# A change to a kernel

A Trainium2 kernel in raw Bass. Each change is traced through the code before it is run; then its result is given, and at the end why.

## The inputs

From the reference program:

~~~python
D_MODEL = 1024
BATCH = 1
SEQ = 256
DEPTH = 2
D_MIX = D_MODEL
D_FF = 2816
NSA_HEADS = 8
NSA_KV_GROUPS = 2
NSA_HEAD_DIM = 64
NSA_GROUP_SIZE = NSA_HEADS // NSA_KV_GROUPS
NSA_OUT = NSA_HEADS * NSA_HEAD_DIM
NSA_KV_DIM = NSA_KV_GROUPS * NSA_HEAD_DIM
CMP_BLOCK = 32
CMP_STRIDE = 16
SLC_BLOCK = 64
SLC_TOPK = 8
WINDOW = 512
Q_BLOCK = 128
POOL_WINDOWS = (2, 4, 8, 16)
POOL_GROUPS = 4
POOL_GROUP_DIM = 64
POOL_DIM = POOL_GROUPS * POOL_GROUP_DIM
GLA_HEADS = 4
GLA_KEY_DIM = 32
GLA_VAL_DIM = 64
GLA_GATE_RANK = 16
GLA_TAU = 16.0
GLA_CHUNK = 64
GLA_QK = GLA_HEADS * GLA_KEY_DIM
GLA_OUT = GLA_HEADS * GLA_VAL_DIM
IN_SPLITS = (NSA_OUT, NSA_KV_DIM, NSA_KV_DIM, NSA_KV_DIM, NSA_KV_DIM, NSA_KV_DIM, NSA_KV_DIM,
             3 * NSA_HEADS, POOL_DIM, GLA_QK, GLA_QK, GLA_OUT, GLA_GATE_RANK, GLA_OUT)
D_IN = NSA_OUT + 6 * NSA_KV_DIM + 3 * NSA_HEADS + POOL_DIM + 2 * GLA_QK + 2 * GLA_OUT + GLA_GATE_RANK
ALPHA = (2.0 * DEPTH) ** 0.25
LN_EPS = 1e-5
def setup_inputs(seed=0):
    out = dict(first_inputs(seed))
    for name, value in second_inputs(seed + 1).items():
        if name != "x":
            out[name + "_2"] = value
    return out
def setup_inputs(seed=0):
    import zlib
    import numpy as np
    out = dict(_drawn_inputs(seed))
    spreads = {}
    factors = {'gla_ba': 4.08, 'gla_norm_g': 3.192}
    for name, (base, spread) in spreads.items():
        noise = np.random.default_rng([zlib.crc32(name.encode()), seed]).standard_normal(out[name].shape)
        drawn = base * np.exp(spread * noise) if base else spread * noise
        out[name] = __import__('jax').numpy.asarray(drawn.astype(out[name].dtype))
    for name, factor in factors.items():
        out[name] = (out[name] * factor).astype(out[name].dtype)
    return out
~~~

## The kernel

This version passes the check below. Parts that the changes do not touch are left out, as marked.

~~~python
from contextlib import ExitStack
import math
import concourse.bass as bass
from concourse import mybir
F32 = mybir.dt.float32
F32R = mybir.dt.float32r
BF16 = mybir.dt.bfloat16
ALU = mybir.AluOpType
ACT = mybir.ActivationFunctionType
AX = mybir.AxisListType
P = 128
D = 1024
KT = D // P
SEQ = 256
TT = SEQ // P
# ... lines 16 to 19 left out
RMS_EPS = 1e-6
# ... lines 21 to 24 left out
CW = 256
# ... lines 26 to 36 left out
        self.sem, self.per = ctx.enter_context(nc.semaphore(name)), per
    def count(self, turn, k):
        assert 0 <= k < self.per
        return turn * self.per + k + 1
class Chain:
    def __init__(self, eng, sem):
        self.eng, self.sem, self.n = eng, sem, 0
    def mark(self, ins):
        self.n += 1
        ins.then_inc(self.sem, 1)
        return self.n
    def wait(self, n=None):
        self.eng.wait_ge(self.sem, self.n if n is None else n)
    def link(self, ins):
        self.mark(ins)
        self.wait()
# ... lines 53 to 173 left out
def two_block_model(nc, w, out, upto="all", debug=None, stop_after=None):
# ... lines 175 to 184 left out
    def sb(name, shape, dt=F32):
        return ctx.enter_context(nc.sbuf_tensor(name, shape, dt))
    def signal(name, per):
        return Signal(ctx, nc, name, per)
    def semaphore(name):
# ... lines 190 to 194 left out
    aT_hi = sb("aT_hi", [P, KT, SEQ], F32R)
    aT_lo = sb("aT_lo", [P, KT, SEQ], F32R)
# ... lines 197 to 199 left out
    NW = 10
    ws = [sb(f"ws{k}", [P, 2048]) for k in range(NW)]
    consts = sb("consts", [P, N_CONST])
    zrow = sb("zrow", [1, 512], BF16)
    ones = sb("ones", [P, 1])
    small = sb("small", [P, 640])
    ps = ctx.enter_context(nc.psum_tensor("ps", [P, 8, 512], F32))
    c_at = {name: slice(a, b) for name, (a, b) in CONST_AT.items()}
    ident = consts[:, c_at["ident"]]
# ... lines 209 to 226 left out
    turned = signal("turned_by_pe", 2 * TT)
    aT_hi_set = signal("aT_hi_set", 2 * TT)
    aT_lo_set = signal("aT_lo_set", 2 * TT)
    act_chain = semaphore("act_chain")
    dve_chain = semaphore("dve_chain")
# ... lines 232 to 255 left out
    def load_chunk(sp, n):
        if n >= RAW:
            sp.wait_ge(lo_ready, n - RAW + 1)
        for piece in plan[n]:
            if piece[0] == "half":
                _, g, r, src = piece
                dst = raw[64 * g:64 * g + 64, n % RAW, r * D:(r + 1) * D]
            else:
                dst, src = slot_view(raw, n, piece), piece[3]
# ... lines 265 to 278 left out
    def product(pe, dst, l_hi, l_lo, r_hi, r_lo, start, stop):
# ... lines 280 to 284 left out
    def features_product(pe, n, bank, turn=0, tiles=2, xpass=None):
# ... lines 286 to 294 left out
    def tokens_product(pe, n, bank, width=CW):
# ... lines 296 to 344 left out
        features_product(pe, n0, 4, xpass=xpass)
# ... lines 346 to 385 left out
    def hidden_vector(dve, n, hid, buf, bank, gate, turn=0, step=0, war=True):
# ... lines 387 to 414 left out
    def ffn_sync(sp, l, j):
# ... lines 416 to 420 left out
        with sp.Fori(0, (FF_STEPS - 1) // 2) as it:
            for b in range(2):
                n = n0 + 2 + 3 * b
                for q, m in ((0, wg), (1, wu)):
                    wait_slot(sp, n + q, it)
                    src = m[:, bass.ds((1 + b) * CW + it * (2 * CW), CW)].rearrange("(k p) c -> p k c", p=P)
                    sp.dma_start(slot_view(raw, n + q, plan[n + q][0]), src).then_inc(raw_landed[(n + q) % RAW], 16)
                wait_slot(sp, n + 2, it)
                src = wd[bass.ds(b * CW + it * (2 * CW), CW), :].rearrange("(r p) c -> p r c", p=P)
# ... lines 430 to 436 left out
        features_product(pe, n0, 4, xpass=xpass)
# ... lines 438 to 489 left out
    def mlp_sync(sp, i):
# ... lines 491 to 493 left out
        with sp.Fori(0, (MLP_STEPS - 1) // 3) as it:
            for b in range(3):
                n = n0 + 1 + 2 * b
                wait_slot(sp, n, it)
                src = w1[:, bass.ds((1 + b) * CW + it * (3 * CW), CW)].rearrange("(k p) c -> p k c", p=P)
                sp.dma_start(slot_view(raw, n, plan[n][0]), src).then_inc(raw_landed[n % RAW], 16)
                wait_slot(sp, n + 1, it)
                src = w2[bass.ds(b * CW + it * (3 * CW), CW), :].rearrange("(r p) c -> p r c", p=P)
                sp.dma_start(slot_view(raw, n + 1, plan[n + 1][0]), src).then_inc(raw_landed[(n + 1) % RAW], 16)
        load_chunk(sp, n0 + 2 * MLP_STEPS - 1)
    def turn_tensor(pe, xpass, src, ready, scaled=False):
# ... lines 505 to 531 stand in the diff
    stats = small[:, 0:24].rearrange("p (t a b) -> p t a b", a=2, b=6)
    mv = small[:, 24:28].rearrange("p (t a) -> p t a", a=2)
    ve = small[:, 28:30]
    rstd = small[:, 30:32]
    mhalf = small[:, 34:66]
    eps_d = small[:, 32:33]
    def norm_vector(dve, q, scale, n_last):
        ch = Chain(dve, dve_chain)
        ch.n = dve_steps[0]
        for t in range(TT):
# ... lines 542 to 546 left out
            ch.wait(m)
            ch.link(nc.vector.bn_aggr(mv[:, t, :], stats[:, t, :, :].rearrange("p a b -> p (a b)")))
            nc.vector.tensor_scalar(ve[:, t:t + 1], mv[:, t, 1:2], LN_EPS / ALPHA ** 2, None, ALU.add).then_inc(ln_var.sem, 1)
# ... lines 550 to 729 left out
            nc.tensor.matmul(ps[:, 4, s], la[:, s], consts[:, c_at["upto"]], start=True, stop=True)
            last = nc.tensor.matmul(ps[:, 4, SEQ + t * P:SEQ + (t + 1) * P], consts[:, c_at["after"]], la[:, s],
                                    start=True, stop=True)
# ... lines 733 to 837 left out
        ch = Chain(act, act_chain)
        ch.n = act_steps[0]
        act.wait_ge(la_pre.sem, la_pre.count(l, 0))
        ch.link(nc.scalar.activation(absz, ps[:, 3, 0:SEQ], ACT.Abs))
        ch.link(nc.scalar.activation(absz, absz, ACT.Exp, scale=-1.0))
# ... lines 843 to 880 left out
    def mix_vector(dve, l):
        n0 = start["mix", l]
        ch = Chain(dve, dve_chain)
        ch.n = dve_steps[0]
        for m in range(11):
# ... lines 886 to 888 left out
            if m in (2, 3):
# ... lines 890 to 892 left out
                for r in range(2):
                    rows = slice(64 * r, 64 * r + 64)
                    src = window_view(ps[rows, m, :], r)
# ... lines 896 to 974 left out
        def peaks(e):
# ... lines 976 to 980 left out
            src = [ps[:, b0, 0:P], ps[:, b0, P:384], ps[:, b0 + 1, 0:P], ps[:, b0 + 1, P:384],
# ... lines 982 to 1022 left out
    M = ws[9].rearrange("p (t c) -> p t c", c=D)
    junk = ws[1].rearrange("p (t c) -> p t c", c=D)
    pre_g = ws[7][:, 0:D]
    diag = ws[7][:, D:D + 2 * P].rearrange("p (t s) -> p t s", t=TT)
# ... lines 1027 to 1044 left out
    def prenorm_scalar(act, q):
        for t in range(TT):
            wait_x(act, q, t)
            nc.scalar.activation(junk[:, t, :], x[:, t, :], ACT.Square, accum_out=ss2[:, t:t + 1]).then_inc(pre_sq.sem, 1)
# ... lines 1049 to 1052 left out
        nc.vector.scalar_tensor_tensor(out=H[:, t, :], in0=x[:, t, :], scalar=ROOT_D, in1=pre_g, op0=ALU.mult, op1=ALU.mult)
    def token_factors(dve, q, t):
        dve.wait_ge(pre_rs.sem, pre_rs.count(q, t))
# ... lines 1056 to 1062 stand in the diff
    def prenorm_pool(pool, q):
        for t in range(TT):
            pool.wait_ge(pre_sq.sem, pre_sq.count(q, t))
            nc.gpsimd.tensor_tensor(ve2[:, t:t + 1], ss2[:, t:t + 1], eps_d, ALU.add).then_inc(pool_chain, 1)
            pool_steps[0] += 1
            pool.wait_ge(pool_chain, pool_steps[0])
            nc.gpsimd.tensor_tensor(rs2[:, t:t + 1], ve2[:, t:t + 1], mhalf[:, 0:1], ALU.pow).then_inc(pre_rs.sem, 1)
# ... lines 1070 to 1077 left out
        ch = Chain(dve, dve_chain)
        ch.n = dve_steps[0]
# ... lines 1080 to 1106 left out
    def addnorm_pool(pool, a):
        if a:
            pool.wait_ge(add_done.sem, add_done.count(a - 1, TT - 1))
        pool.dma_start(gb[:, 1, :], w["norm_g_2"][a // 2, 1 + 2 * (a % 2):2 + 2 * (a % 2), :].to_broadcast([P, D])).then_inc(add_gain.sem, 16)
        if a + 1 < 2 * DEPTH_2:
            load_pre_gain(pool, a + 1)
        for t in range(TT):
            pool.wait_ge(add_var.sem, add_var.count(a, t))
            nc.gpsimd.tensor_tensor(rs3[:, t:t + 1], ve3[:, t:t + 1], mhalf[:, 0:1], ALU.pow).then_inc(add_rs.sem, 1)
    add_last = []
    for i in range(DEPTH_2):
        add_last += [start["out", i] + 3, start["mlp", i] + 2 * MLP_STEPS - 1]
# ... lines 1119 to 1160 stand in the diff
    def loader(pool):
        def load(dst, src):
            pool.dma_start(dst, src).then_inc(m_landed, 16)
# ... lines 1164 to 1170 left out
    def mixer_tensor(pe, i, xpass, xpass_out):
        wait_turned(pe, xpass)
# ... lines 1173 to 1175 left out
        ch = Chain(act, act_chain)
        ch.n = act_steps[0]
# ... lines 1178 to 1181 left out
        ch = Chain(dve, dve_chain)
        ch.n = dve_steps[0]
# ... lines 1184 to 1189 left out
    og = ws[5].rearrange("p (t c) -> p t c", c=D)
# ... lines 1191 to 1208 left out
    taken = signal("values_taken", HN)
# ... lines 1210 to 1214 left out
    def mlstm_tensor(pe, i):
# ... lines 1216 to 1238 left out
        def scores(h):
# ... lines 1240 to 1245 left out
            for t in range(TT):
                last = nc.tensor.matmul(ps[:, 2 + b, t * P:(t + 1) * P], cgate[:, t, h:h + 1].to_broadcast([P, P]),
                                        ident, start=True, stop=True)
# ... lines 1249 to 1275 left out
    def mlstm_scalar(act, i, ch):
# ... lines 1277 to 1280 left out
        for m in range(1, 13):
            split_high(act, n0 + m + 3)
            b = (m - 1) % 4
            if m <= 4:
                act.wait_ge(weights_used, n0 + m + 1)
                dst = cols(0, 512 * (m - 1), 512 * m)
                nc.scalar.copy(dst, ps[:, b, :]).then_inc(ml_act.sem, 1)
            elif m >= 9:
                act.wait_ge(weights_used, n0 + m + 1)
                c = slice(CW * (m - 9), CW * (m - 8))
                nc.scalar.activation(og[:, :, c], ps[:, b, :].rearrange("p (t c) -> p t c", t=TT), ACT.Tanh, scale=0.5).then_inc(ml_act.sem, 1)
# ... lines 1292 to 1295 left out
        def copies(h):
# ... lines 1297 to 1299 left out
            nc.scalar.copy(head_turned(h), ps[:, 4 + h % 2, 0:384]).then_inc(pT_act.sem, 1)
        for h in range(HN + 1):
            if h < HN:
                st, E = ml_st[:, h % 2, :], cols(6, 1024 * (h % 2) + 512, 1024 * (h % 2) + 896)
                act.wait_ge(peaked.sem, peaked.count(2, h))
                nc.scalar.activation(E[:, 0:P], E[:, 0:P], ACT.Exp, bias=st[:, 2:3])
                nc.scalar.activation(E[:, P:384], E[:, P:384], ACT.Exp, bias=st[:, 3:4])
# ... lines 1307 to 1312 stand in the diff
        wait_params(dve, i)
        dve.wait_ge(weights_used, n0 + 1)
        nc.vector.tensor_tensor(raw_g[:], ps[:, 7, :].rearrange("p (t c) -> p t c", t=TT)[:, :, 0:16],
                                gate_b.unsqueeze(1).to_broadcast([P, TT, 16]), ALU.add).then_inc(ml_pre.sem, 1)
# ... lines 1317 to 1329 left out
        nc.vector.scalar_tensor_tensor(out=lnf[:], in0=raw_g[:, :, 8:16], scalar=0.0, in1=absf[:], op0=ALU.min,
                                       op1=ALU.subtract).then_inc(ml_lf.sem, 1)
# ... lines 1332 to 1347 left out
        def weights(h):
# ... lines 1349 to 1355 left out
            nc.vector.tensor_tensor_reduce(out=Pw[:, P:384], in0=ps[:, b, P:384], in1=E[:, P:384], scale=0.125, scalar=0.0,
                                           op0=ALU.mult, op1=ALU.add, accum_out=st[:, 7:8]).then_inc(weighed.sem, 1)
# ... lines 1358 to 1362 left out
        def scaled(h):
            st, b = ml_st[:, h % 2, :], h % 2
            dve.wait_ge(summed.sem, summed.count(2, h))
            ch.mark(nc.vector.tensor_scalar(M4[:, 0, h, :], ps[:, 6 + b, 0:P], st[:, 10:11], None, ALU.mult))
            nc.vector.tensor_scalar(M4[:, 1, h, :], ps[:, 6 + b, P:SEQ], st[:, 11:12], None, ALU.mult).then_inc(taken.sem, 1)
        for h in range(HN + 1):
            if h < HN:
                peaks(h)
# ... lines 1371 to 1378 stand in the diff
    kT8 = ws[2].rearrange("p (f s) -> p f s", s=SEQ)
    rope = param[:, 0:2 * ROT].rearrange("p (t a c) -> p t a c", t=TT, a=2)
    lam_p = param[:, 32:288]
    df_gain = param[:, 288:416]
# ... lines 1383 to 1386 left out
    LAMBDA_INIT = 0.8 - 0.6 * math.exp(-0.3 * 2)
# ... lines 1388 to 1400 left out
    df_gain_landed = semaphore("diff_gain_landed")
# ... lines 1402 to 1407 left out
        for v, src in ((0, ws[1]), (1, ws[3])):
# ... lines 1409 to 1434 left out
    def diff_scalar(act, i, ch):
# ... lines 1436 to 1451 left out
        for h in range(HN + 1):
# ... lines 1453 to 1459 left out
            if h:
                act.wait_ge(p_turned.sem, p_turned.count(3, h - 1))
                if h >= 3:
                    act.wait_ge(summed.sem, summed.count(3, h - 3))
# ... lines 1464 to 1469 stand in the diff
        wait_params(dve, i)
        ch.link(nc.vector.tensor_tensor_reduce(out=rt[:, 7, 0, :, :].rearrange("p h c -> p (h c)")[:, 0:64], in0=lam_p[:, 0:64],
                                               in1=lam_p[:, 64:128], scale=1.0, scalar=0.0, op0=ALU.mult, op1=ALU.add,
# ... lines 1473 to 1476 left out
        def rotate(v, tok):
# ... lines 1478 to 1484 left out
            ch.wait()
# ... lines 1486 to 1500 left out
        def peaks(h):
# ... lines 1502 to 1509 left out
            ch.wait()
            nc.vector.tensor_scalar(st[:, 4:8], st[:, 0:4], -0.125, None, ALU.mult).then_inc(peaked.sem, 1)
        def weights(h):
# ... lines 1513 to 1516 left out
            for t in range(TT):
                ch.mark(nc.vector.tensor_scalar(E[:, DIFF_PART[2 + t]], E[:, DIFF_PART[2 + t]], st[:, 14 + t:15 + t], None, ALU.mult))
            ch.wait()
            for t in range(TT):
                last = nc.vector.scalar_tensor_tensor(out=E[:, DIFF_PART[t]], in0=E[:, DIFF_PART[t]], scalar=st[:, 12 + t:13 + t],
                                                      in1=E[:, DIFF_PART[2 + t]], op0=ALU.mult, op1=ALU.add)
# ... lines 1523 to 1535 stand in the diff
    g_kbT = ws[8].rearrange("p (f s) -> p f s", s=SEQ)
    def by_head(k):
        return ws[k].rearrange("p (t h v) -> p t h v", t=TT, v=P)
    g_kb, g_k, g_v, g_z, g_dec, g_A, g_Y, g_T, g_TT = (by_head(k) for k in (2, 3, 4, 5, 6, 7, 1, 8, 9))
    g_value, g_kcdT, g_S2 = by_head(1), by_head(7), ws[8].rearrange("p (r c) -> p r c", r=2)
    g_Sd = ws[2][:, 0:D]
    levels = param[:, 0:LEVELS * P].rearrange("p (v s) -> p v s", s=P)
    g_gain = param[:, 768:896]
    conv_rows = param[0:96, 896:1024]
    conv_w = small[:, 488:584].rearrange("p (j f) -> p j f", j=4)
    a_log, dt_b = small[:, 584:592], small[:, 592:600]
    th = lambda k: small[:, 272 + 16 * k:288 + 16 * k].rearrange("p (t h) -> p t h", h=HN)
    g_g, g_ln, g_beta, g_gc, g_eg, g_es, g_brk, g_rkes = (th(k) for k in range(8))
# ... lines 1549 to 1554 stand in the diff
    gd_tap0, gd_conv, gd_silu = gp("first_tap", 12), gp("convolved", 12), gp("activated", 12)
# ... lines 1556 to 1562 stand in the diff
    gd_kbe, gd_kst = gp("beta_k_decayed", 4), gp("state_keys", 4)
    inv_y, inv_ys, inv_z, inv_t = (gp("inverse_right", 4 * LEVELS), gp("inverse_right_set", 4 * LEVELS),
                                   gp("inverse_both", 4 * LEVELS), gp("inverse_set", 4 * LEVELS))
    gd_val, gd_vals, gd_kcd, gd_kcds = gp("values", 4), gp("values_set", 4), gp("state_reads", 4), gp("state_reads_set", 4)
    gd_p1, gd_vn, gd_p2, gd_S = gp("read_of_state", 3), gp("new_values", 3), gp("state_gain", 3), gp("state", 3)
    gd_o1, gd_o1t, gd_o2, gd_o2t = gp("state_output", 3), gp("state_output_taken", 3), gp("chunk_output", 2), gp("chunk_output_taken", 2)
    UNITS = [(t, half) for t in range(TT) for half in range(2)]
    def gdn_pool(pool, i):
        j = i // 3
        load = loader(pool)
        load(levels[:], w["const_levels"].rearrange("p (v s) -> p v s", s=P))
        load(conv_rows, w["gdn_conv_2"][j].rearrange("j (f c) -> (j f) c", c=P))
# ... lines 1575 to 1583 stand in the diff
        tokens_product(pe, n0, 3, GDN_AB)
        nc.tensor.transpose(ps[:, 7, 0:96], conv_rows, ident[0:96, 0:96]).then_inc(gd_cwT.sem, 1)
        upto, after = consts[:, c_at["upto"]], consts[:, c_at["after"]]
        for m in range(1, 17):
# ... lines 1588 to 1593 stand in the diff
                tokens_product(pe, n0 + m, (m - 1) % 3)
            if m == 3:
                pe.wait_ge(gd_g.sem, gd_g.count(j, 0))
# ... lines 1597 to 1606 left out
                for u, (t, half) in enumerate(UNITS):
                    for q in range(4):
                        h = 4 * half + q
# ... lines 1610 to 1651 stand in the diff
                h = 4 * half + q
                last = nc.tensor.matmul(ps[:, u, q * P:(q + 1) * P], g_kT[:, h, s], g_qT[:, h, s], start=True, stop=True)
            last.then_inc(gd_at.sem, 1)
# ... lines 1655 to 1674 left out
        for u, (t, half) in enumerate(UNITS):
# ... lines 1676 to 1718 left out
    def gdn_scalar(act, i, ch):
# ... lines 1720 to 1733 left out
        for m in range(1, 17):
# ... lines 1735 to 1737 left out
            if m <= 12:
                for a in range(2):
                    f = 2 * (m - 1) + a
                    last = nc.scalar.activation(conv_dst(m)[:, a, :], ps[:, b, a * SEQ:(a + 1) * SEQ], ACT.Copy,
                                                scale=conv_w[:, 3, f:f + 1])
                last.then_inc(gd_tap0.sem, 1)
            else:
                c = slice(2 * (m - 13), 2 * (m - 12))
                nc.scalar.activation(g_z[:, :, c, :], ps[:, b, :].rearrange("p (t h v) -> p t h v", t=TT, v=P), ACT.Silu).then_inc(gd_z.sem, 1)
            if 2 <= m <= 13:
                activate(m - 1)
            if m == 4:
                act.wait_ge(gd_sums.sem, gd_sums.count(j, 0))
                for k, (dst, c) in enumerate(((g_eg, 0), (g_es, 16))):
                    nc.scalar.activation(dst[:], ps[:, 3, c:c + 16].rearrange("p (t h) -> p t h", h=HN), ACT.Exp).then_inc(gd_sexp.sem, 1)
                nc.scalar.activation(g_el[:], ps[:, 3, 32:64].rearrange("p (c h) -> p c h", h=HN), ACT.Exp).then_inc(gd_sexp.sem, 1)
                for u, (t, half) in enumerate(UNITS):
                    act.wait_ge(gd_D.sem, gd_D.count(j, u))
                    d = g_dec[:, t, 4 * half:4 * half + 4, :]
                    nc.scalar.activation(d, d, ACT.Exp).then_inc(gd_Dexp.sem, 1)
            if m in (6, 10):
# ... lines 1759 to 1779 stand in the diff
        nc.vector.tensor_tensor(g_g[:], ps[:, 3, :].rearrange("p (t c) -> p t c", t=TT)[:, :, 0:8],
                                dt_b.unsqueeze(1).to_broadcast([P, TT, HN]), ALU.add).then_inc(gd_u.sem, 1)
        dve.wait_ge(gd_cwT.sem, gd_cwT.count(j, 0))
        nc.vector.tensor_copy(conv_w[:], ps[:, 7, 0:96].rearrange("p (j f) -> p j f", j=4)).then_inc(gd_cw.sem, 1)
        dve.wait_ge(gd_lnset.sem, gd_lnset.count(j, 0))
        ch.link(nc.vector.scalar_tensor_tensor(out=g_g[:], in0=g_g[:], scalar=0.0, in1=g_ln[:], op0=ALU.max, op1=ALU.add))
# ... lines 1786 to 1790 left out
        for m in range(1, 17):
            split_low(dve, n0 + m + 3)
            b = (m - 1) % 3
            if m <= 12:
                dve.wait_ge(gd_tap0.sem, gd_tap0.count(j, m - 1))
                for s in range(1, 4):
# ... lines 1797 to 1802 left out
                    if s < 3:
                        ch.wait()
                last.then_inc(gd_conv.sem, 1)
            if m == 4:
                dve.wait_ge(gd_sexp.sem, gd_sexp.count(j, 2))
                ch.link(nc.vector.tensor_copy(g_gc[:], ps[:, 3, 0:16].rearrange("p (t h) -> p t h", h=HN)))
                for u, (t, half) in enumerate(UNITS):
                    dve.wait_ge(gd_rows.sem, gd_rows.count(j, u))
                    for q in range(4):
                        h = 4 * half + q
# ... lines 1813 to 1845 stand in the diff
            dve.wait_ge(gd_a.sem, gd_a.count(j, u))
            nc.vector.tensor_tensor(g_A[:, t, hs, :], ps[:, 4 + u, :].rearrange("p (h v) -> p h v", v=P), g_dec[:, t, hs, :],
                                    ALU.mult).then_inc(gd_as.sem, 1)
        for u, (t, half) in enumerate(UNITS):
            hs = slice(4 * half, 4 * half + 4)
# ... lines 1851 to 1856 left out
        for v in range(LEVELS):
            for u, (t, half) in enumerate(UNITS):
                hs = slice(4 * half, 4 * half + 4)
# ... lines 1860 to 1862 left out
                if v == 0:
                    nc.vector.tensor_tensor(g_kb[:, t, hs, :], g_kb[:, t, hs, :], four(g_eg[:, t, hs]), ALU.mult).then_inc(gd_kbe.sem, 1)
                    nc.vector.tensor_tensor(g_k[:, t, hs, :], g_k[:, t, hs, :], four(g_rkes[:, t, hs]), ALU.mult).then_inc(gd_kst.sem, 1)
            for u, (t, half) in enumerate(UNITS):
                hs = slice(4 * half, 4 * half + 4)
# ... lines 1868 to 1871 left out
                if 0 < v < LEVELS - 1:
                    ch.mark(nc.vector.tensor_tensor(g_T[:, t, hs, :], g_T[:, t, hs, :], ps[:, u, :].rearrange("p (h v) -> p h v", v=P),
                                                    ALU.subtract))
                nc.vector.tensor_tensor(g_TT[:, t, hs, :], g_TT[:, t, hs, :] if v else bc(ident),
# ... lines 1876 to 1881 stand in the diff
            nc.vector.tensor_copy(g_kcdT[:, t, hs, :], ps[:, 4 + u, :].rearrange("p (h v) -> p h v", v=P)).then_inc(gd_kcds.sem, 1)
        dve.wait_ge(gd_kcds.sem, gd_kcds.count(j, 3))
        ch.mark(nc.vector.memset(M[0:64, 0, :], 0.0))
        pair = lambda b, r=slice(0, P): ps[r, b:b + 2, :].rearrange("p b c -> p (b c)")
        dve.wait_ge(gd_sexp.sem, gd_sexp.count(j, 2))
        for c in range(4):
            t, r = c // 2, slice(64 * (c % 2), 64 * (c % 2) + 64)
            val = g_value[r, t, :, :].rearrange("p h v -> p (h v)")
            if c:
# ... lines 1891 to 1893 left out
                nc.vector.tensor_tensor(val, val, pair(0, r), ALU.subtract).then_inc(gd_vn.sem, 1)
# ... lines 1895 to 1898 left out
            if c < 3:
                dve.wait_ge(gd_p2.sem, gd_p2.count(j, c))
                if c:
                    ch.wait(m)
                    nc.vector.tensor_tensor(g_S2[:, (c + 1) % 2, :], g_Sd, pair(4), ALU.add).then_inc(gd_S.sem, 1)
# ... lines 1904 to 1906 left out
            if c:
                dve.wait_ge(gd_o1.sem, gd_o1.count(j, c - 1))
                nc.vector.tensor_tensor(M4[r, t, :, :], pair(2, r).rearrange("p (h v) -> p h v", v=P),
                                        eight(g_eg[r, t, :], 64), ALU.mult).then_inc(gd_o1t.sem, 1)
            if c % 2:
                dve.wait_ge(gd_o2.sem, gd_o2.count(j, t))
# ... lines 1913 to 1920 stand in the diff
            for j in range(2):
                if j == 1:
# ... lines 1923 to 1963 left out
    def _(sp):
# ... lines 1965 to 1983 left out
    def _(pool):
# ... lines 1985 to 2000 left out
    def _(act):
# ... lines 2002 to 2024 left out
    def _(dve):
# ... lines 2026 to 2030 left out
        for st in ST:
            if st[0] == "ffn":
                ffn_vector(dve, st[1], st[2])
            elif st[0] == "norm":
                scale, n_last = st[3]
# ... lines 2036 to 2052 left out
    def _(pe):
# ... lines 2054 to 2094 left out
~~~

## The check

Each version is built for the chip and then run in the instruction-level simulator with its race detector on. The run must end, and the outputs must be finite and agree with the reference within bounds. A version can fail by a data race, a semaphore race, a deadlock, NaN or inf, wrong values, a read of memory that it has not written, or a refusal by the build. The simulator fills memory that was never written with NaN and refuses most reads of bytes that still belong to an earlier tile. The race detector takes semaphore waits and drains, with what follows from them, as order. Queue order serves between TensorE's matmuls and transposes, except in the row-tile case below; on another engine it does not order a compute instruction's write after an earlier compute instruction's read, whatever the distance. It also counts as data races, when nothing orders them, two engines on one PSUM bank and 32-partition quadrant, reads included; two matmuls from different row tiles of one tiling mode into one bank and quadrant; and two Pool instructions in which different Q7 cores both read or both write the same 16 partitions, the cores being counted from each operand's start partition. A wait on an engine's compute instruction covers its earlier compute instructions. Most reads of SBUF or PSUM bytes last written under another tensor's name are refused, padding included.

## Change 1, to the kernel above

~~~diff
--- before.py
+++ after.py
@@ -505,27 +505,28 @@
         for t in range(TT):
             ready(pe, t)
             for half in range(2):
-                for q in range(4):
-                    k = 4 * half + q
-                    o, tile = ps[:, 4 + 2 * t + half, q * P:(q + 1) * P], src[:, t, k * P:(k + 1) * P]
-                    if scaled:
-                        last = nc.tensor.matmul(o, tile, diag[:, t, :], start=True, stop=True)
-                    else:
-                        last = nc.tensor.transpose(o, tile, ident)
-                last.then_inc(turned.sem, 1)
-    def turn_scalar(act, xpass):
-        for t in range(TT):
-            for half in range(2):
-                act.wait_ge(turned.sem, turned.count(xpass, 2 * t + half))
-                nc.scalar.copy(aT_hi[:, 4 * half:4 * half + 4, t * P:(t + 1) * P],
-                               ps[:, 4 + 2 * t + half, :].rearrange("p (q c) -> p q c", c=P)).then_inc(aT_hi_set.sem, 1)
-    def turn_vector(dve, xpass):
-        for t in range(TT):
-            for half in range(2):
-                dve.wait_ge(aT_hi_set.sem, aT_hi_set.count(xpass, 2 * t + half))
-                s = (slice(None), slice(4 * half, 4 * half + 4), slice(t * P, (t + 1) * P))
-                nc.vector.tensor_tensor(aT_lo[s], ps[:, 4 + 2 * t + half, :].rearrange("p (q c) -> p q c", c=P),
-                                        aT_hi[s].bitcast(F32), ALU.subtract).then_inc(aT_lo_set.sem, 1)
+                turn_bank(pe, src, t, half, scaled)
+    def turn_bank(pe, src, t, half, scaled=False):
+        for q in range(4):
+            k = 4 * half + q
+            o, tile = ps[:, 4 + 2 * t + half, q * P:(q + 1) * P], src[:, t, k * P:(k + 1) * P]
+            if scaled:
+                last = nc.tensor.matmul(o, tile, diag[:, t, :], start=True, stop=True)
+            else:
+                last = nc.tensor.transpose(o, tile, ident)
+        last.then_inc(turned.sem, 1)
+    BY_TILE = [(t, half) for t in range(TT) for half in range(2)]
+    def turn_scalar(act, xpass, order=BY_TILE):
+        for e, (t, half) in enumerate(order):
+            act.wait_ge(turned.sem, turned.count(xpass, e))
+            nc.scalar.copy(aT_hi[:, 4 * half:4 * half + 4, t * P:(t + 1) * P],
+                           ps[:, 4 + 2 * t + half, :].rearrange("p (q c) -> p q c", c=P)).then_inc(aT_hi_set.sem, 1)
+    def turn_vector(dve, xpass, order=BY_TILE):
+        for e, (t, half) in enumerate(order):
+            dve.wait_ge(aT_hi_set.sem, aT_hi_set.count(xpass, e))
+            s = (slice(None), slice(4 * half, 4 * half + 4), slice(t * P, (t + 1) * P))
+            nc.vector.tensor_tensor(aT_lo[s], ps[:, 4 + 2 * t + half, :].rearrange("p (q c) -> p q c", c=P),
+                                    aT_hi[s].bitcast(F32), ALU.subtract).then_inc(aT_lo_set.sem, 1)
     def wait_turned(pe, xpass):
         pe.wait_ge(aT_lo_set.sem, aT_lo_set.count(xpass, 2 * TT - 1))
     Z = ws[2].rearrange("p (t c) -> p t c", c=D)
@@ -1056,7 +1057,7 @@
         nc.vector.tensor_scalar(diag[:, t, :], ident, rs2[:, t:t + 1], None, ALU.mult).then_inc(pre_done.sem, 1)
     def load_pre_gain(pool, q):
         if q % 2:
-            pool.wait_ge(out_set.sem, out_set.count(q // 2, TT - 1))
+            pool.wait_ge(out_set.sem, out_set.count(q // 2, 1))
         elif q:
             pool.wait_ge(pre_done.sem, pre_done.count(q - 1, TT - 1))
         pool.dma_start(pre_g, w["norm_g_2"][q // 2, 2 * (q % 2):2 * (q % 2) + 1, :].to_broadcast([P, D])).then_inc(pre_gain.sem, 16)
@@ -1119,42 +1120,60 @@
     HN = 8
     param = gb[:, 0, :]
     m_landed = semaphore("mixer_parameters_landed")
-    out_ss = signal("mixer_head_squares", 1)
-    out_rs = signal("mixer_head_rsqrt", 1)
-    out_set = signal("mixer_output_set", TT)
-    ss_h, rs_h = small[:, 240:256], small[:, 256:272]
+    out_sq = signal("mixer_output_squares", 2)
+    out_ss = signal("mixer_head_squares", 2)
+    out_rs = signal("mixer_head_rsqrt", 2)
+    out_set = signal("mixer_output_set", 2)
     M4 = ws[9].rearrange("p (t h v) -> p t h v", t=TT, v=P)
-    def head_norm_vector(dve, i, ch, factors):
-        sqs = ws[8].rearrange("p (h v) -> p h v", v=P)
-        flat = ws[9].rearrange("p (h v) -> p h v", v=P)
-        ch.link(nc.vector.tensor_tensor(sqs, flat, flat, ALU.mult))
-        ch.link(nc.vector.tensor_reduce(ss_h, sqs, AX.X, ALU.add))
-        nc.vector.tensor_scalar(ss_h, ss_h, 1.0 / P, RMS_EPS, ALU.mult, ALU.add).then_inc(out_ss.sem, 1)
-        for fac in factors:
-            ch.link(nc.vector.tensor_tensor(M4, M4, fac, ALU.mult))
-        dve.wait_ge(out_rs.sem, out_rs.count(i, 0))
-        for t in range(TT):
-            nc.vector.tensor_tensor(M4[:, t, :, :], M4[:, t, :, :],
-                                    rs_h[:, HN * t:HN * (t + 1)].unsqueeze(2).to_broadcast([P, HN, P]),
-                                    ALU.mult).then_inc(out_set.sem, 1)
+    head_ss, head_rs = (small[:, c:c + 16].rearrange("p (g c) -> p g c", g=2) for c in (240, 256))
+    def output_group(i, g):
+        if i % 3 == 0:
+            return M4[:, g, :, :].unsqueeze(1), *(s.rearrange("p (t h v) -> p t h v", t=1, v=P)
+                                                  for s in (ws[4][:, 0:D], ws[2][:, D:2 * D]))
+        return M4[:, :, 4 * g:4 * g + 4, :], *(s.rearrange("p (t h v) -> p t h v", t=TT, v=P)
+                                               for s in (ws[8][:, 0:D], ws[8][:, D:2 * D]))
+    def head_norm_scalar(act, i, g):
+        part, squares, _ = output_group(i, g)
+        nc.scalar.activation(squares, part, ACT.Square).then_inc(out_sq.sem, 1)
+    def head_norm_vector(dve, i, ch, g, factor, scale=None):
+        part, squares, product = output_group(i, g)
+        ss, n = head_ss[:, g, :], ch.mark(nc.vector.tensor_tensor(product, part, factor, ALU.mult))
+        dve.wait_ge(out_sq.sem, out_sq.count(i, g))
+        ch.link(nc.vector.tensor_reduce(ss.rearrange("p (t h) -> p t h", t=part.shape[1]), squares, AX.X, ALU.add))
+        if scale is not None:
+            ch.link(nc.vector.tensor_tensor(ss, ss, scale, ALU.mult))
+        nc.vector.tensor_scalar(ss, ss, 1.0 / P, RMS_EPS, ALU.mult, ALU.add).then_inc(out_ss.sem, 1)
+        dve.wait_ge(out_rs.sem, out_rs.count(i, g))
+        ch.wait(n)
+        rs = head_rs[:, g, :].rearrange("p (t h) -> p t h", t=part.shape[1])
+        nc.vector.tensor_tensor(part, product, rs.unsqueeze(3).to_broadcast(list(part.shape)), ALU.mult).then_inc(out_set.sem, 1)
     def head_norm_pool(pool, i):
-        pool.wait_ge(out_ss.sem, out_ss.count(i, 0))
-        nc.gpsimd.tensor_tensor(rs_h, ss_h, mhalf[:, 0:16], ALU.pow).then_inc(out_rs.sem, 1)
+        for g in range(2):
+            pool.wait_ge(out_ss.sem, out_ss.count(i, g))
+            nc.gpsimd.tensor_tensor(head_rs[:, g, :], head_ss[:, g, :], mhalf[:, 0:8], ALU.pow).then_inc(out_rs.sem, 1)
+    def out_order(i):
+        return [(t, half) for t in range(TT) for half in range(2)] if i % 3 == 0 else [(t, half) for half in range(2) for t in range(TT)]
     def out_tensor(pe, i, xpass):
-        turn_tensor(pe, xpass, M, lambda pe, t: pe.wait_ge(out_set.sem, out_set.count(i, t)))
+        by_tile = i % 3 == 0
+        for e, (t, half) in enumerate(out_order(i)):
+            if e % 2 == 0:
+                pe.wait_ge(out_set.sem, out_set.count(i, e // 2))
+            if e == 1 and not by_tile:
+                pe.wait_ge(taken.sem, taken.count(i - 1, HN - 1))
+            turn_bank(pe, M, t, half)
         open_accumulators(pe)
         pair = lambda t, r: t[:, 2 * r:2 * r + 2, :].rearrange("p k s -> p (k s)")
-        first, second = (lambda k=k: pe.wait_ge(aT_lo_set.sem, aT_lo_set.count(xpass, k)) for k in (2, 3))
+        first, second = (lambda k=k: pe.wait_ge(aT_lo_set.sem, aT_lo_set.count(xpass, k)) for k in ((2 if by_tile else 1), 3))
         first()
         for r in range(2):
             rows_product(pe, start["out", i] + r, pair(aT_hi, r), pair(aT_lo, r))
         last_rows(pe, [(start["out", i] + r, pair(aT_hi, r), pair(aT_lo, r), second) for r in (2, 3)], 3 * DEPTH + 2 * i)
     def out_scalar(act, i, xpass):
-        turn_scalar(act, xpass)
+        turn_scalar(act, xpass, out_order(i))
         for r in range(2):
             split_high(act, start["out", i] + r + 3)
     def out_vector(dve, i, xpass):
-        turn_vector(dve, xpass)
+        turn_vector(dve, xpass, out_order(i))
         for r in range(2):
             split_low(dve, start["out", i] + r + 3)
     loads_before = [0, 5, 8, 11]
@@ -1307,6 +1326,9 @@
                 nc.scalar.activation(st[:, 4:6], st[:, 4:6], ACT.Exp).then_inc(exped.sem, 1)
             if h:
                 copies(h - 1)
+            if h in (5, 8):
+                act.wait_ge(taken.sem, taken.count(0, 3 if h == 5 else 7))
+                head_norm_scalar(act, i, h // 8)
     def mlstm_vector(dve, i, ch):
         n0 = start["in", i]
         split_low(dve, n0 + 3)
@@ -1371,8 +1393,10 @@
                 weights(h)
             if h:
                 scaled(h - 1)
-        dve.wait_ge(taken.sem, taken.count(0, HN - 1))
-        head_norm_vector(dve, i, ch, [og.rearrange("p t (h v) -> p t h v", v=P)])
+            if h in (5, 8):
+                g = h // 8
+                dve.wait_ge(taken.sem, taken.count(0, 4 * g + 3))
+                head_norm_vector(dve, i, ch, g, og.rearrange("p t (h v) -> p t h v", v=P)[:, :, 4 * g:4 * g + 4, :])
     q_tok = ws[1].rearrange("p (t h c) -> p t h c", t=TT, c=64)
     k_tok = ws[3].rearrange("p (t h c) -> p t h c", t=TT, c=64)
     qT8 = ws[0].rearrange("p (f s) -> p f s", s=SEQ)
@@ -1464,6 +1488,9 @@
                 nc.scalar.copy(head_turned(h - 1), ps[:, 4 + (h - 1) % 2, 0:384]).then_inc(pT_act.sem, 1)
                 act.wait_ge(summed.sem, summed.count(3, h - 1))
                 nc.scalar.copy(M4[:, :, h - 1, :], ps[:, 6 + (h - 1) % 2, 0:SEQ].rearrange("p (t v) -> p t v", t=TT)).then_inc(taken.sem, 1)
+            if h in (4, 8):
+                act.wait_ge(taken.sem, taken.count(1, h - 1))
+                head_norm_scalar(act, i, h // 8)
     DIFF_PART = [slice(0, P), slice(P, 384), slice(384, 512), slice(512, 768)]
     def diff_vector(dve, i, ch):
         n0 = start["in", i]
@@ -1523,13 +1550,15 @@
                 if t == 0:
                     ch.mark(last)
             last.then_inc(weighed.sem, 1)
+        dve.wait_ge(df_gain_landed, 16)
+        ch.link(nc.vector.tensor_scalar(df_gain, df_gain, 1.0 - LAMBDA_INIT, None, ALU.mult))
         for h in range(HN):
             peaks(h)
             weights(h)
-        dve.wait_ge(df_gain_landed, 16)
-        ch.link(nc.vector.tensor_scalar(df_gain, df_gain, 1.0 - LAMBDA_INIT, None, ALU.mult))
-        dve.wait_ge(taken.sem, taken.count(1, HN - 1))
-        head_norm_vector(dve, i, ch, [df_gain.unsqueeze(1).unsqueeze(1).to_broadcast([P, TT, HN, P])])
+            if h in (5, 7):
+                g = h // 7
+                dve.wait_ge(taken.sem, taken.count(1, 4 * g + 3))
+                head_norm_vector(dve, i, ch, g, df_gain.unsqueeze(1).unsqueeze(1).to_broadcast([P, TT, 4, P]))
     g_qT = ws[0].rearrange("p (f s) -> p f s", s=SEQ)
     g_kT = ws[1].rearrange("p (f s) -> p f s", s=SEQ)
     g_vT = ws[9].rearrange("p (f s) -> p f s", s=SEQ)
@@ -1549,6 +1578,7 @@
     g_el = small[:, 400:432].rearrange("p (c h) -> p c h", h=HN)
     g_r = small[:, 432:464].rearrange("p (a t h) -> p a t h", a=2, h=HN)
     g_ea = small[:, 464:472]
+    g_rq2 = small[:, 472:488].rearrange("p (t h) -> p t h", h=HN)
     gp = lambda name, per: signal("gdn_" + name, per)
     gd_cwT, gd_cw = gp("taps_turned", 1), gp("taps_set", 1)
     gd_u, gd_lnset, gd_tb, gd_g = gp("decay_input", 1), gp("decay_logs", 1), gp("beta_tanh", 1), gp("log_decay", 1)
@@ -1556,7 +1586,7 @@
     gd_z = gp("output_gate", 4)
     gd_sums, gd_sexp, gd_rows, gd_D, gd_Dexp, gd_dec = (gp("chunk_sums", 1), gp("chunk_exps", 3), gp("sum_rows", 4),
                                                         gp("differences", 4), gp("decays", 4), gp("decays_masked", 4))
-    gd_sq, gd_ss, gd_ssx, gd_r = gp("squares", 2), gp("square_sums", 1), gp("square_sums_set", 1), gp("norms", 1)
+    gd_sq, gd_ss, gd_ssx, gd_r = gp("squares", 2), gp("square_sums", 2), gp("square_sums_set", 2), gp("norms", 2)
     gd_kt, gd_kc, gd_vt, gd_vc = gp("k_turned", 4), gp("k_copied", 4), gp("v_turned", 4), gp("v_scaled", 4)
     gd_kb, gd_kbt, gd_kbc = gp("beta_k", 4), gp("beta_k_turned", 4), gp("beta_k_copied", 4)
     gd_a, gd_as, gd_at, gd_ats = gp("a_product", 4), gp("a_set", 4), gp("attn_product", 4), gp("attn_set", 4)
@@ -1575,9 +1605,10 @@
         load(g_gain, w["gdn_norm_g_2"][j:j + 1, :].to_broadcast([P, P]))
         load(a_log, w["gdn_a_log_2"][j:j + 1, :].to_broadcast([P, HN]))
         load(dt_b, w["gdn_dt_bias_2"][j:j + 1, :].to_broadcast([P, HN]))
-        pool.wait_ge(gd_ssx.sem, gd_ssx.count(j, 0))
-        flat = small[:, 432:464]
-        nc.gpsimd.tensor_tensor(flat, flat, mhalf[:, 0:32], ALU.pow).then_inc(gd_r.sem, 1)
+        for a in range(2):
+            pool.wait_ge(gd_ssx.sem, gd_ssx.count(j, a))
+            flat = small[:, 432 + 16 * a:448 + 16 * a]
+            nc.gpsimd.tensor_tensor(flat, flat, mhalf[:, 0:16], ALU.pow).then_inc(gd_r.sem, 1)
     def gdn_tensor(pe, i):
         j, n0 = i // 3, start["in", i]
         wait_params(pe, i)
@@ -1588,6 +1619,37 @@
             if m >= 4:
                 s, e = (gd_conv, m - 4) if m - 3 <= 12 else (gd_z, m - 16)
                 pe.wait_ge(s.sem, s.count(j, e))
+            if m in (8, 12):
+                a, sqT = (0, g_kbT) if m == 8 else (1, ws[7].rearrange("p (f s) -> p f s", s=SEQ))
+                pe.wait_ge(gd_sq.sem, gd_sq.count(j, a))
+                pe.wait_ge(gd_D.sem, gd_D.count(j, 3))
+                if a:
+                    pe.wait_ge(gd_ssx.sem, gd_ssx.count(j, 0))
+                for t in range(TT):
+                    for h in range(HN):
+                        e = 64 + 16 * a + 8 * t + h
+                        last = nc.tensor.matmul(ps[:, 3, e:e + 1], sqT[:, h, t * P:(t + 1) * P], ones[:], start=True, stop=True)
+                last.then_inc(gd_ss.sem, 1)
+            if m == 12:
+                for u, (t, half) in enumerate(UNITS):
+                    for q in range(4):
+                        last = nc.tensor.transpose(ps[:, 4 + u, q * P:(q + 1) * P], g_kT[:, 4 * half + q, t * P:(t + 1) * P], ident)
+                    last.then_inc(gd_kt.sem, 1)
+            if m == 15:
+                pe.wait_ge(gd_silu.sem, gd_silu.count(j, 11))
+                for u, (t, half) in enumerate(UNITS):
+                    pe.wait_ge(gd_kc.sem, gd_kc.count(j, u))
+                    for q in range(4):
+                        last = nc.tensor.transpose(ps[:, 4 + u, q * P:(q + 1) * P], g_vT[:, 4 * half + q, t * P:(t + 1) * P], ident)
+                    last.then_inc(gd_vt.sem, 1)
+            if m == 16:
+                pe.wait_ge(gd_kb.sem, gd_kb.count(j, 3))
+                pe.wait_ge(gd_vc.sem, gd_vc.count(j, 3))
+                for b in range(4):
+                    for a in range(2):
+                        for t in range(TT):
+                            last = nc.tensor.transpose(ps[:, 4 + b, a * SEQ + t * P:a * SEQ + (t + 1) * P], g_kb[:, t, 2 * b + a, :], ident)
+                    last.then_inc(gd_kbt.sem, 1)
             if m <= 12:
                 features_product(pe, n0 + m, (m - 1) % 3)
             else:
@@ -1610,42 +1672,14 @@
                         last = nc.tensor.matmul(ps[:, 4 + u, q * P:(q + 1) * P], g_g[:, t, h:h + 1].to_broadcast([P, P]), upto,
                                                 start=True, stop=True)
                     last.then_inc(gd_rows.sem, 1)
-            if m == 13:
-                pe.wait_ge(gd_sq.sem, gd_sq.count(j, 1))
-                pe.wait_ge(gd_sexp.sem, gd_sexp.count(j, 2))
-                for a, sqT in ((0, g_kbT), (1, ws[7].rearrange("p (f s) -> p f s", s=SEQ))):
-                    for t in range(TT):
-                        for h in range(HN):
-                            e = 64 + 16 * a + 8 * t + h
-                            last = nc.tensor.matmul(ps[:, 3, e:e + 1], sqT[:, h, t * P:(t + 1) * P], ones[:], start=True, stop=True)
-                last.then_inc(gd_ss.sem, 1)
-                for u, (t, half) in enumerate(UNITS):
-                    pe.wait_ge(gd_D.sem, gd_D.count(j, u))
-                    for q in range(4):
-                        last = nc.tensor.transpose(ps[:, 4 + u, q * P:(q + 1) * P], g_kT[:, 4 * half + q, t * P:(t + 1) * P], ident)
-                    last.then_inc(gd_kt.sem, 1)
-        for u, (t, half) in enumerate(UNITS):
-            pe.wait_ge(gd_kc.sem, gd_kc.count(j, u))
-            if u == 0:
-                pe.wait_ge(gd_silu.sem, gd_silu.count(j, 11))
-            for q in range(4):
-                last = nc.tensor.transpose(ps[:, 4 + u, q * P:(q + 1) * P], g_vT[:, 4 * half + q, t * P:(t + 1) * P], ident)
-            last.then_inc(gd_vt.sem, 1)
-        pe.wait_ge(gd_kb.sem, gd_kb.count(j, 3))
-        pe.wait_ge(gd_z.sem, gd_z.count(j, 3))
-        for b in range(4):
-            for a in range(2):
-                for t in range(TT):
-                    last = nc.tensor.transpose(ps[:, b, a * SEQ + t * P:a * SEQ + (t + 1) * P], g_kb[:, t, 2 * b + a, :], ident)
-            last.then_inc(gd_kbt.sem, 1)
         pe.wait_ge(gd_kbc.sem, gd_kbc.count(j, 3))
         for u, (t, half) in enumerate(UNITS):
-            pe.wait_ge(gd_vc.sem, gd_vc.count(j, u))
             s = slice(t * P, (t + 1) * P)
             for q in range(4):
                 h = 4 * half + q
                 last = nc.tensor.matmul(ps[:, 4 + u, q * P:(q + 1) * P], g_kT[:, h, s], g_kbT[:, h, s], start=True, stop=True)
             last.then_inc(gd_a.sem, 1)
+        pe.wait_ge(gd_z.sem, gd_z.count(j, 3))
         for u, (t, half) in enumerate(UNITS):
             s = slice(t * P, (t + 1) * P)
             for q in range(4):
@@ -1759,21 +1793,26 @@
                 src, dst = ((ws[0], ws[8]), (ws[1], ws[7]))[m == 10]
                 act.wait_ge(gd_silu.sem, gd_silu.count(j, 3 if m == 6 else 7))
                 nc.scalar.activation(dst[:], src[:], ACT.Square).then_inc(gd_sq.sem, 1)
-        for u, (t, half) in enumerate(UNITS):
-            act.wait_ge(gd_kt.sem, gd_kt.count(j, u))
-            nc.scalar.copy(g_k[:, t, 4 * half:4 * half + 4, :], ps[:, 4 + u, :].rearrange("p (h v) -> p h v", v=P)).then_inc(gd_kc.sem, 1)
-        act.wait_ge(gd_ss.sem, gd_ss.count(j, 0))
-        for b in range(4):
-            act.wait_ge(gd_kbt.sem, gd_kbt.count(j, b))
-            nc.scalar.copy(g_kbT[:, 2 * b:2 * b + 2, :], ps[:, b, :].rearrange("p (a s) -> p a s", a=2)).then_inc(gd_kbc.sem, 1)
+            if m == 12:
+                for u, (t, half) in enumerate(UNITS):
+                    act.wait_ge(gd_kt.sem, gd_kt.count(j, u))
+                    nc.scalar.copy(g_k[:, t, 4 * half:4 * half + 4, :], ps[:, 4 + u, :].rearrange("p (h v) -> p h v", v=P)).then_inc(gd_kc.sem, 1)
+            if m == 15:
+                for b in range(4):
+                    act.wait_ge(gd_kbt.sem, gd_kbt.count(j, b))
+                    nc.scalar.copy(g_kbT[:, 2 * b:2 * b + 2, :], ps[:, 4 + b, :].rearrange("p (a s) -> p a s", a=2)).then_inc(gd_kbc.sem, 1)
         for u, (t, half) in enumerate(UNITS):
             act.wait_ge(gd_val.sem, gd_val.count(j, u))
             nc.scalar.copy(g_value[:, t, 4 * half:4 * half + 4, :], ps[:, u, :].rearrange("p (h v) -> p h v", v=P)).then_inc(gd_vals.sem, 1)
+        for t in range(TT):
+            act.wait_ge(gd_o2t.sem, gd_o2t.count(j, t))
+            head_norm_scalar(act, i, t)
     def gdn_vector(dve, i, ch):
         j, n0 = i // 3, start["in", i]
         upto = consts[:, c_at["upto"]]
         four = lambda s: s.unsqueeze(2).to_broadcast([P, 4, P])
         eight = lambda s, n=P: s.unsqueeze(2).to_broadcast([n, HN, P])
+        rq, rk = g_r[:, 0, :, :], g_r[:, 1, :, :]
         split_low(dve, n0 + 3)
         wait_params(dve, i)
         dve.wait_ge(weights_used, n0 + 1)
@@ -1813,33 +1852,35 @@
                         last = nc.vector.tensor_scalar(g_dec[:, t, h, :], ps[:, 4 + u, q * P:(q + 1) * P], g_gc[:, t, h:h + 1],
                                                        0.0, ALU.subtract, ALU.min)
                     last.then_inc(gd_D.sem, 1)
-        dve.wait_ge(gd_ss.sem, gd_ss.count(j, 0))
-        nc.vector.tensor_scalar(small[:, 432:464], ps[:, 3, 64:96], RMS_EPS, None, ALU.add).then_inc(gd_ssx.sem, 1)
-        dve.wait_ge(gd_z.sem, gd_z.count(j, 3))
-        ch.mark(nc.vector.tensor_tensor(g_z[:], g_z[:], g_gain.unsqueeze(1).unsqueeze(1).to_broadcast([P, TT, HN, P]), ALU.mult))
-        for u, (t, half) in enumerate(UNITS):
-            hs = slice(4 * half, 4 * half + 4)
-            dve.wait_ge(gd_vt.sem, gd_vt.count(j, u))
-            nc.vector.tensor_tensor(g_v[:, t, hs, :], ps[:, 4 + u, :].rearrange("p (h v) -> p h v", v=P), four(g_beta[:, t, hs]),
-                                    ALU.mult).then_inc(gd_vc.sem, 1)
-        dve.wait_ge(gd_r.sem, gd_r.count(j, 0))
-        rq, rk = g_r[:, 0, :, :], g_r[:, 1, :, :]
-        ch.mark(nc.vector.tensor_scalar(rq, rq, float(P) ** -0.5, None, ALU.mult))
-        ch.mark(nc.vector.tensor_tensor(g_brk[:], g_beta[:], rk, ALU.mult))
-        dve.wait_ge(gd_sexp.sem, gd_sexp.count(j, 1))
-        ch.mark(nc.vector.tensor_tensor(g_rkes[:], g_es[:], rk, ALU.mult))
-        ch.wait()
-        for u, (t, half) in enumerate(UNITS):
-            hs = slice(4 * half, 4 * half + 4)
-            dve.wait_ge(gd_kc.sem, gd_kc.count(j, u))
-            nc.vector.tensor_tensor(g_kb[:, t, hs, :], g_k[:, t, hs, :], four(g_brk[:, t, hs]), ALU.mult).then_inc(gd_kb.sem, 1)
-        for u, (t, half) in enumerate(UNITS):
-            dve.wait_ge(gd_Dexp.sem, gd_Dexp.count(j, u))
-            for q in range(4):
-                h = 4 * half + q
-                last = nc.vector.scalar_tensor_tensor(out=g_dec[:, t, h, :], in0=g_dec[:, t, h, :], scalar=rk[:, t, h:h + 1],
-                                                      in1=upto, op0=ALU.mult, op1=ALU.mult)
-            last.then_inc(gd_dec.sem, 1)
+            if m in (8, 12):
+                a = m // 12
+                dve.wait_ge(gd_ss.sem, gd_ss.count(j, a))
+                nc.vector.tensor_scalar(small[:, 432 + 16 * a:448 + 16 * a], ps[:, 3, 64 + 16 * a:80 + 16 * a], RMS_EPS, None,
+                                        ALU.add).then_inc(gd_ssx.sem, 1)
+            if m == 13:
+                dve.wait_ge(gd_r.sem, gd_r.count(j, 1))
+                ch.mark(nc.vector.tensor_scalar(rq, rq, float(P) ** -0.5, None, ALU.mult))
+                ch.mark(nc.vector.tensor_tensor(g_brk[:], g_beta[:], rk, ALU.mult))
+                ch.mark(nc.vector.tensor_tensor(g_rkes[:], g_es[:], rk, ALU.mult))
+                ch.wait()
+                for u, (t, half) in enumerate(UNITS):
+                    hs = slice(4 * half, 4 * half + 4)
+                    dve.wait_ge(gd_kc.sem, gd_kc.count(j, u))
+                    nc.vector.tensor_tensor(g_kb[:, t, hs, :], g_k[:, t, hs, :], four(g_brk[:, t, hs]), ALU.mult).then_inc(gd_kb.sem, 1)
+            if m == 14:
+                for u, (t, half) in enumerate(UNITS):
+                    hs = slice(4 * half, 4 * half + 4)
+                    dve.wait_ge(gd_vt.sem, gd_vt.count(j, u))
+                    nc.vector.tensor_tensor(g_v[:, t, hs, :], ps[:, 4 + u, :].rearrange("p (h v) -> p h v", v=P), four(g_beta[:, t, hs]),
+                                            ALU.mult).then_inc(gd_vc.sem, 1)
+            if m == 15:
+                for u, (t, half) in enumerate(UNITS):
+                    dve.wait_ge(gd_Dexp.sem, gd_Dexp.count(j, u))
+                    for q in range(4):
+                        h = 4 * half + q
+                        last = nc.vector.scalar_tensor_tensor(out=g_dec[:, t, h, :], in0=g_dec[:, t, h, :], scalar=rk[:, t, h:h + 1],
+                                                              in1=upto, op0=ALU.mult, op1=ALU.mult)
+                    last.then_inc(gd_dec.sem, 1)
         for u, (t, half) in enumerate(UNITS):
             hs = slice(4 * half, 4 * half + 4)
             dve.wait_ge(gd_dec.sem, gd_dec.count(j, u))
@@ -1876,6 +1917,15 @@
                                         ps[:, 4 + u, :].rearrange("p (h v) -> p h v", v=P), ALU.subtract).then_inc(inv_t.sem, 1)
                 if v < LEVELS - 1:
                     dve.wait_ge(inv_t.sem, inv_t.count(j, 4 * v + u))
+            if 1 <= v <= 4:
+                t, f = (v - 1) % 2, g_z[:, (v - 1) % 2, :, :]
+                if v == 1:
+                    dve.wait_ge(gd_z.sem, gd_z.count(j, 3))
+                if v == 3:
+                    ch.wait()
+                nc.vector.tensor_tensor(f, f, g_gain.unsqueeze(1).to_broadcast([P, HN, P]) if v < 3 else eight(rq[:, t, :]),
+                                        ALU.mult).then_inc(dve_chain, 1)
+                ch.n += 1
         for u, (t, half) in enumerate(UNITS):
             hs = slice(4 * half, 4 * half + 4)
             dve.wait_ge(gd_kcd.sem, gd_kcd.count(j, u))
@@ -1913,8 +1963,8 @@
                 dve.wait_ge(gd_o1t.sem, gd_o1t.count(j, c - 1))
                 nc.vector.tensor_tensor(M[:, t, :], M[:, t, :], pair(6), ALU.add).then_inc(gd_o2t.sem, 1)
                 dve.wait_ge(gd_o2t.sem, gd_o2t.count(j, t))
-                ch.link(nc.vector.tensor_tensor(M4[:, t, :, :], M4[:, t, :, :], eight(rq[:, t, :]), ALU.mult))
-        head_norm_vector(dve, i, ch, [g_z])
+                ch.mark(nc.vector.tensor_tensor(g_rq2[:, t, :], rq[:, t, :], rq[:, t, :], ALU.mult))
+                head_norm_vector(dve, i, ch, t, g_z[:, t, :, :], g_rq2[:, t, :])
     def order_of_stages(upto):
         st, xp, q = [], 0, 0
         for l in range(DEPTH):
~~~

### Trace

1. Hunks in order.
 - `turn_bank` split out of `turn_tensor`. `turn_scalar` and `turn_vector` take an order and count by position `e`. Banks 4..7, `aT_hi`, `aT_lo`.
 - `load_pre_gain` waits `out_set` index 1. It writes `ws[7][:, 0:D]`.
 - Head norm split into two groups: new `out_sq`, `out_ss`/`out_rs` per 2, `head_ss` at 240..255, `head_rs` at 256..271, scratch `ws[8]` or `ws[4]`/`ws[2]`. `out_tensor` has new order and waits.
 - mLSTM: Square on ScalarE and norm on VectorE at h=5, 8.
 - Diff: ScalarE at h=4, 8, VectorE at h=5, 7. Gain scaling moved in front of the head loop.
 - GDN: `g_rq2` at 472..487, `gd_ss/gd_ssx/gd_r` per 2, sums at m=8, 12, k turned at 12, v at 15, beta-k at 16, in banks 4..7.
 - GDN ScalarE and VectorE blocks moved into the m loop. `g_z` factors applied in levels 1..4. Per-tile norm in the state loop.

2. Turn order. The default order gives e = 2t+half, the old count. For i%3 != 0 it is (0,0),(1,0),(0,1),(1,1), banks 4, 6, 5, 7. Rows 0 and 1 read k tiles 0..3, half 0 for both tokens, complete at e=1: `first` waits index 1. By tile, half 0 completes at e=2, and index 2 is waited. `second` waits 3. Both match.

3. mLSTM, PSUM in `out_tensor`. Does e=0 write bank 4 while ScalarE still reads it? `copies(6)` reads bank 4. PE's sum for head 6 takes that copy as operand, though its waits are left out. e=1 writes bank 6, last read by `scaled(6)`; the line `pe.wait_ge(taken.sem, taken.count(i - 1, HN - 1))` covers it. At e=2, `out_set(i,1)` follows everything on VectorE and, through `out_sq(i,1)`, ScalarE's earlier copies. Banks 5 and 7 are free.

4. mLSTM, waits. VectorE h=5: `peaks(5)`, `weights(5)`, `scaled(4)`, wait taken(0,3), product, wait `out_sq(1,0)`. ScalarE h=5: exps, `copies(4)`, wait taken(0,3), which VectorE set at h=4, then Square. No circle. At h=8 both wait taken(0,7), set by `scaled(7)` just before on VectorE. Pool answers `out_ss` in order g=0, 1.
 Scratch reuse: the second Square writes `ws[8][:, 0:D]`, which the reduce of g=0 read; taken(0,7) is a VectorE instruction after that reduce. The second product writes `ws[8][:, D:2D]`, read by the g=0 final multiply; VectorE's own wait on taken(0,7) covers that earlier read. The write to `part` needs ScalarE's read done (`out_sq`) and its own product done (`ch.wait(n)`). All ordered. Whether the left-out mLSTM lines place anything else in `ws[8]` cannot be seen.

5. Diff. ScalarE at h=4 has just copied head 3 and incremented taken(1,3). VectorE at h=5 waits taken(1,3), needing summed(3,3), from weights(3), long issued. At h=7 VectorE waits taken(1,7), which ScalarE does at h=8 after weighed(7), already issued: `weights(h)` stands before it. Groups are 5//7=0 and 7//7=1, ScalarE 4//8=0 and 8//8=1. The second Square follows summed(7), which follows weighed(7), behind the first reduce. The moved gain scaling waits `df_gain_landed`; the DMA's issue line is left out, so whether it depends on the head loop cannot be read.

6. GDN bank 3. Does the m=8 matmul into `ps[:, 3, 64..79]` meet a reader? ScalarE reads bank 3 for `gd_sexp` 0..2; VectorE waits sexp(2), copies 0:16, then makes gd_D. PE waits gd_D(3), hence after both. At m=12 it waits `gd_ssx(j,0)`, the read of the first sums. VectorE reads columns 80..95 at m=12. Next bank-3 write is attention u=3, behind gd_kbc(3), which follows kb(3) and so that read. Ordered.

7. GDN banks 4..7. kt at PE m=12 is after gd_D(3); vt at m=15 waits kc(u); kbt at m=16 waits vc(3); `gd_a` waits kbc(3). Each write follows the previous reader. Attention into banks 0..3 waits gd_z(3), and conv(11) was waited at m=15.

8. GDN deadlock trial. PE m=12 needs sq(1), from ScalarE m=10 after silu(7), made by `activate(8)` at m=9. VectorE m=12 waits ss(1), issued before product 12; its preceding conv waits tap0(11), needing product 12, which nothing of VectorE m=12 holds back. ScalarE m=12 gets kt from the same point. PE m=15 needs silu(11) from ScalarE m=13, after product 13. VectorE m=14 waits vt, issued before product 15. PE m=16 needs kb(3) (VectorE 13), vc(3) (VectorE 14), gd_z(0). ScalarE m=15 waits product 15, then kbt from PE m=16 ahead of product 16. The lookahead split n0+18 wants at most product 15 used, if three weight slots exist; that is issued earlier. No circle.

9. GDN scalars. Pool raises 432..447 then 448..463; VectorE waits gd_r(1), covering both. `g_rkes` reads `g_es`; sexp(2) was waited at m=4. `ch.wait()` precedes kb. The squares in `ws[8]` are overwritten by kbc only after kbt, a later PE instruction than both sums.

10. `g_z`: v=1, 2 multiply tiles 0 and 1 by the gain after gd_z(3); v=3 waits the chain, then v=3, 4 multiply by rq. The increment is paired with `ch.n += 1`. The constant LEVELS is left out, but `g_gain` starts at 768 = 6·128, consistent with six levels. The wait on gd_kcds(3) orders these writes before the product reads.

11. Algebra. Before: o·rq is squared, normed, then times z·gain. Now the product is o·(z·gain·rq), and the sum of o² is multiplied by rq² before 1/P and epsilon. Identical in exact arithmetic. The `g_rq2` write is marked; `ch.link` of the reduce waits past it before the scale is read.

12. State-loop scratch. t=0 scratch is `ws[4][:, 0:D]` and `ws[2][:, D:2D]`. `g_Sd` is `ws[2][:, 0:D]` and the state is `ws[8]`, so both are avoided. `g_v` was last needed for the values, behind gd_val, waited by ScalarE; g_kb for state reads, behind gd_kcd. At t=1, wait gd_o2t(1) covers old reads by VectorE. PE's turn of t=0 into banks 4, 5 follows its c=3 work, which needed gd_S(2), the last read of `pair(4)`. Banks 6, 7 wait out_set(i,1).

13. Operand form. `part` for GDN is [P,1,8,128] while `g_z[:, t, :, :]` is [P,8,128]. Element counts and order agree; whether the builder demands equal rank is not shown, and the Trainium skill does not say. The other shapes match: rs [P,1,8] broadcast to [P,1,8,128]. Pool operands are SBUF only. Column ranges 472..487 sit between `g_ea` (to 472) and `conv_w` (488).

14. Weighing. No printed line leaves a race, a cycle or a wrong value. The remaining risks are the rank difference of the GDN factor, unseen users of `ws[8]`, and the unseen gain DMA. The riskiest new access is PE writing bank 6 at e=1 while the last heads are evacuated; `taken.count(i - 1, HN - 1)` closes it. The forecast is a pass.

Verdict before the run: it passes the check (chance of passing: 75 in 100).

### Result

The version passed the check.

## Why change 1 passed

A near version failed with a data race:

~~~text
PsumBankConflict: PSUM bank conflict (core 0): PE WRITE(ps) and the earlier DVE READ(ps) both use PSUM bank 6, partitions 0-31, and nothing orders them: the earlier instruction is DVE instruction #1377 and engine PE is only synchronized with DVE instructions through #1372.
[cut]
~~~

From that version to this one:

~~~diff
--- before.py
+++ after.py
@@ -1159,4 +1159,6 @@
             if e % 2 == 0:
                 pe.wait_ge(out_set.sem, out_set.count(i, e // 2))
+            if e == 1 and not by_tile:
+                pe.wait_ge(taken.sem, taken.count(i - 1, HN - 1))
             turn_bank(pe, M, t, half)
         open_accumulators(pe)
~~~

The tightest place is the early turn of the mLSTM output. `out_order(i)` makes e=1 the tile (1,0), so `turn_bank` writes bank 4 + 2·1 + 0 = 6. The only output wait before it is `out_set.count(i, 0)` at e=0. That group is finished inside `if h in (5, 8):` at h=5, before VectorE issues `scaled(6)` at h=7, which reads `ps[:, 6 + b, ...]` with b=0.

The line that keeps it right is `pe.wait_ge(taken.sem, taken.count(i - 1, HN - 1))`. For i=1 it waits for the last increment of `scaled(7)`, and a wait on an engine's compute instruction covers its earlier compute instructions, `scaled(6)` included. For i=2 it waits for ScalarE's copy of head 7, which likewise covers the copy of head 6.

The near version differs by this wait alone. Its message names a PE write after a VectorE read of bank 6, #1377, with PE synchronized only through #1372; the reader is likely one of the two in `scaled(6)`. The deciding rule is the checker's: two engines on one bank and quadrant need an order. The Trainium skill's PSUM page states the same collision for the chip. The new version on a chip: not run.

The trace in hindsight. The forecast was right. Step 3 decided it: it named bank 6 at e=1, `scaled(6)` as the last reader and the `taken` wait that closes it, the pair the near version's message points to. The result settles the rank doubt of step 13 (`[P,1,8,128]` against `[P,8,128]`), the gain DMA of step 5 and the possible other users of `ws[8]` in step 4. Step 3 on bank 4, step 8 on the weight slots, step 10 on the level count, and step 12 on PE's c=3 work and the last reads of `g_v` and `g_kb` rested on left-out lines; the pass agrees with them.

To carry over. When an output is consumed in groups before the producing loop ends, list for each early TensorE write the last reader of that PSUM bank, and check that the wait covers that reader and not merely the group's data.
